# A change to a kernel

A Trainium2 kernel in raw Bass. Each change is traced through the code before it is run; then its result is given, and at the end why.

## The inputs

From the reference program:

~~~python
D_MODEL = 1024
BATCH = 1
SEQ = 512
DEPTH = 1
HG_HEADS = 4
HG_HEAD_K = 128
HG_HEAD_V = 128
HG_KEY = HG_HEADS * HG_HEAD_K
HG_VAL = HG_HEADS * HG_HEAD_V
GLA_HEADS = 4
GLA_HEAD_K = 64
GLA_HEAD_V = 128
GLA_KEY = GLA_HEADS * GLA_HEAD_K
GLA_VAL = GLA_HEADS * GLA_HEAD_V
GLA_GATE_RANK = 16
GLA_GATE_NORMALIZER = 16.0
MIX_WIDTH = HG_VAL + GLA_VAL
IN_SPLITS = (HG_KEY, HG_KEY, HG_VAL, HG_VAL, GLA_KEY, GLA_KEY, GLA_VAL, GLA_GATE_RANK, GLA_VAL)
IN_WIDTH = sum(IN_SPLITS)
CHUNK = 64
PEER_HEADS = 8
PEER_N_KEYS = 128
PEER_N_EXPERTS = PEER_N_KEYS * PEER_N_KEYS
PEER_QUERY_DIM = 256
PEER_HALF = PEER_QUERY_DIM // 2
PEER_TOPK = 16
PEER_BLOCK = 128
EPS = 1e-6
D_MIX = D_MODEL
HEAD_DIM = 64
RET_WIDTH = D_MIX // 2
SB_WIDTH = D_MIX - RET_WIDTH
N_RET_HEADS = RET_WIDTH // HEAD_DIM
N_SB_HEADS = SB_WIDTH // HEAD_DIM
RET_CHUNK = 128
SB_BLOCK = 128
ROPE_BASE = 10000.0
IN_COLS = 4 * RET_WIDTH + 3 * SB_WIDTH
N_KEYS = 128
N_EXPERTS = N_KEYS * N_KEYS
def setup_inputs(seed=0):
    out = dict(first_inputs(seed))
    for name, value in second_inputs(seed + 1).items():
        if name != "x":
            out[name + "_2"] = value
    return out
def setup_inputs(seed=0):
    import zlib
    import numpy as np
    out = dict(_drawn_inputs(seed))
    spreads = {}
    factors = {'hg_lower_logits': 3.486,
     'hg_norm_g': 2.736,
     'sb_q_gain_2': 2.977,
     'sb_k_gain_2': 3.081,
     'gla_norm_g': 3.164,
     'norm2_g': 2.691}
    for name, (base, spread) in spreads.items():
        noise = np.random.default_rng([zlib.crc32(name.encode()), seed]).standard_normal(out[name].shape)
        drawn = base * np.exp(spread * noise) if base else spread * noise
        out[name] = __import__('jax').numpy.asarray(drawn.astype(out[name].dtype))
    for name, factor in factors.items():
        out[name] = (out[name] * factor).astype(out[name].dtype)
    return out
~~~

## The kernel

This version passes the check below. Parts that the changes do not touch are left out, as marked.

~~~python
from contextlib import ExitStack
import numpy as np
import concourse.bass as bass
from concourse import mybir
F32 = mybir.dt.float32
BF16 = mybir.dt.bfloat16
U32 = mybir.dt.uint32
I32 = mybir.dt.int32
ALU = mybir.AluOpType
ACT = mybir.ActivationFunctionType
AX_X = mybir.AxisListType.X
P = 128
# ... lines 13 to 15 left out
NT = SEQ // P
# ... lines 17 to 19 left out
NH, TOPK, NKEY = 8, 16, 128
SLOTS = NH * TOPK
GATHERED = (0, 1)
DENSE = (2, 3)
ND = len(DENSE) * P
QUARTERS = 4
QA = NKEY // QUARTERS
UV = 4
BATCH = 4
BATCHES = ND // BATCH
WIDE = 16
# ... lines 31 to 40 left out
GROUPS = SLOTS // RING
# ... lines 42 to 129 left out
class Chain:
    def __init__(self, eng, sem):
        self.eng, self.sem, self.n = eng, sem, 0
    def __call__(self, ins, lag=0):
        self.n += 1
        ins.then_inc(self.sem, 1)
        if self.n > lag:
            self.eng.wait_ge(self.sem, self.n - lag)
# ... lines 138 to 140 left out
    def next(self, sem, by=1):
        self.n[sem.name] = self.n.get(sem.name, 0) + by
        self.eng.wait_ge(sem, self.n[sem.name])
def build(nc, a, out, mod_dram, x_dram, two_pi):
    with ExitStack() as ctx:
        def sb(name, cols, dt=F32):
            return ctx.enter_context(nc.sbuf_tensor(name, [P, cols], dt))[:, :]
        def sem(name):
            return ctx.enter_context(nc.semaphore(name))
# ... lines 150 to 157 left out
        big = sb("big", 64 * 256)
        wsec.append(big[:, 48 * 256:64 * 256].rearrange("p (k n) -> p k n", k=KC))
# ... lines 160 to 167 left out
        def part(base, at_kib, kib, dt=F32):
            v = base[:, int(at_kib * 256):int((at_kib + kib) * 256)]
            return v if dt == F32 else v.bitcast(dt)
        qT = part(big, 0, 12).rearrange("p (g n) -> p g n", g=6)
        kT = part(big, 12, 12).rearrange("p (g n) -> p g n", g=6)
        cum = part(big, 24, 12).rearrange("p (g n) -> p g n", g=6)
        v1 = part(big, 36, 16).rearrange("p (m t n) -> p m t n", m=2, t=NT)
        sg1 = modm[:, 0:4096].rearrange("p (m t n) -> p m t n", m=2, t=NT)
        NQK = len(IN_TILE) + 2
        qk = [part(big, 52 + 2 * n, 2) for n in range(6)] + [modm[:, 4096 + 512 * n:4608 + 512 * n] for n in range(3)]
# ... lines 178 to 186 left out
        keysT = part(big, 32, 8).rearrange("p (m n) -> p m n", m=16)
        qst = [part(big, 40 + 2 * b, 2) for b in range(2)]
        hn_, x_ = [v.rearrange("p t d -> p (t d)") for v in (hn, x)]
        scores = [part(big, 0, 8), part(hn_, 8, 8), part(big, 16, 8), part(big, 24, 8)]
        late_scores = part(big, 16, 16).rearrange("p (t n) -> p t n", t=2)
        onehot = part(modm, 16, 3, BF16)
        wide_onehot = part(x_, 8, 4, BF16)
        key_grid = part(modm, 16, 1, BF16).rearrange("p (k j) -> p k j", j=BATCH)
        row_at, row_to = part(modm, 16, 0.5), part(modm, 16.5, 0.5)
        cand = part(modm, 17, 0.5).rearrange("p (h n) -> p h n", h=2)
        place_no = part(modm, 19, 1, BF16).rearrange("p (k s) -> p k s", k=TOPK)
        ti = [part(big, 8, 1, U32), part(modm, 20, 1, U32), part(big, 44, 1, U32), part(big, 45, 1, U32)]
        tv = part(modm, 21, 0.25).rearrange("p (s k) -> p s k", k=TOPK)
        of_first, of_second = [part(modm, 21.25 + 0.25 * n, 0.25, BF16) for n in range(2)]
        tib = part(modm, 21.75, 0.5, BF16)
        octets, fours = [part(modm, 22.25 + 0.5 * n, 0.5, U32) for n in range(2)]
        row_no = part(modm, 23.25, 0.5)
        idf = part(modm, 22.25, 0.5)
        ur = [part(w_, 4 * b, 4) for b in range(4)] + [part(big, 4 * b, 4) for b in range(2)]
        vr = [part(w_, 16 + 4 * b, 4) for b in range(4)] + [part(big, 8 + 4 * b, 4) for b in range(2)]
        gates_ = part(big, 32, 32)
# ... lines 208 to 212 left out
        zg_ring = [hT[:, 3 + n, 0:ND] for n in range(4)] + [part(big, 16 + n, 1) for n in range(ZG - 4)]
        zg_first = [part(x_, n, 1) for n in range(EARLY - AHEAD)]
# ... lines 215 to 217 left out
        def zg_pair(e):
            n = e if e < len(zg_first) else (e - len(zg_first)) % ZG
            if e < len(zg_first):
                v = part(x_, n, 2).rearrange("p (e n) -> p e n", e=2)
            elif n < 4:
                v = hT[:, 3 + n:5 + n, 0:ND]
            else:
                v = part(big, 16 + n - 4, 2).rearrange("p (e n) -> p e n", e=2)
# ... lines 226 to 229 left out
        hot = [part(x_, 8 + 3 * b, 3, BF16).rearrange("p (r g a t) -> p r g a t", r=3, a=QA, t=BATCH) for b in range(2)]
        hot_one = part(x_, 14, 1, BF16).rearrange("p (g a t) -> p g a t", a=QA, t=BATCH)
        key_rows = part(x_, 15, 1, BF16).rearrange("p (g a t) -> p g a t", a=QA, t=BATCH)
        rest = part(x_, 14, 1)
# ... lines 234 to 238 left out
        rqT, rkT, sqT, skT = [part(big, 8 * n, 8).rearrange("p (g n) -> p g n", g=4) for n in range(4)]
        rv = part(big, 32, 8).rearrange("p (t n) -> p t n", t=NT)
        sv = part(big, 40, 8).rearrange("p (t n) -> p t n", t=NT)
        rg = part(big, 48, 8).rearrange("p (t n) -> p t n", t=NT)
        dec = [part(big, 56 + 2 * b, 2) for b in range(2)]
        sin = part(big, 60, 0.5).rearrange("p (t n) -> p t n", t=NT)
        nsin = part(big, 60.5, 0.5).rearrange("p (t n) -> p t n", t=NT)
        cos = part(big, 61, 0.5).rearrange("p (t n) -> p t n", t=NT)
        ang = part(big, 61.5, 0.5).rearrange("p (t n) -> p t n", t=NT)
        turn = part(big, 62, 0.5).rearrange("p (t n) -> p t n", t=NT)
        rt = [part(tmp, 2 * n, 2) for n in range(2)]
        sq = part(tmp, 4, 2)
        t3 = part(tmp, 6, 2)
        ab = [part(tmp, 2 * n, 2) for n in range(LOOK + 2)]
        z_bank = [ps[1], ps[4], ps[5]]
        stay = [part(big, 8 * n, 8).rearrange("p (j n) -> p j n", j=NT) for n in range(2)]
        wide_sq = part(tmp, 10, 2)
        near = [x_[:, b * 2048:(b + 1) * 2048].rearrange("p (j n) -> p j n", j=NT) for b in range(2)]
        ada_w = [v.rearrange("p (k n) -> p k n", k=2) for v in (x[:, 0, :], x[:, 1, :], x[:, 2, :], rows[:, 0, :], rows[:, 1, :])]
        stick_sq = [part(tmp, 8 + b, 1) for b in range(2)]
        ss_sticks = small[:, 160:192]
        pos = small[:, 200:204].bitcast(I32)
        posf = small[:, 204:208]
        freq = small[:, 208:240]
        iota = small[:, 240:256]
        ss = small[:, 0:32]
        var = small[:, 32:64]
        std = small[:, 64:96]
        rs = small[:, 96:128]
        nt_ = small[:, 128:160]
        a8, g8, c8 = [[small[:, n + RING * b:n + RING * (b + 1)] for b in range(2)] for n in (160, 168, 176)]
        ccol = sb("ccol", 64)
        lb = sb("lb", 64)
        lb3 = lb[:, 0:24].rearrange("p (r h) -> p r h", r=6)
        bg = lb[:, 32:34]
        keyno = sb("key_numbers", P)
        keyno16 = sb("key_numbers_16", P // 2).bitcast(BF16)
        top_ = sb("chosen", 1024)
        ia = [part(top_, 0, 0.5), part(big, 46, 0.5)]
        ib = [part(top_, 0.5, 0.5), part(big, 46.5, 0.5)]
# ... lines 279 to 284 stand in the diff
        ada_b = [part(tmp, 6 + 2 * b, 2) for b in range(2)]
        ada_sum = [part(top_, 2 * b, 2) for b in range(2)] + [x[:, 3, b * SEC:(b + 1) * SEC] for b in range(2)]
        mod_row = srow[0:1, 512:1024]
        def ada_bank(n):
            return ps[1] if n == ADA_LAST else ps[7]
        ones = sb("ones", P)
        c_top, c_dve, c_act = sem("choice_step"), sem("dve_step"), sem("act_step")
        c_spread, c_picks, c_first = sem("spread_step"), sem("picks_step"), sem("first_key_step")
        x_in = sem("x_landed")
        half_summed = sem("blocks_summed_by_half")
        cond_in = sem("conditions_landed")
        x_again = [sem(f"x_landed_again{b}") for b in range(2)]
        gain_in, ident_in = sem("first_gain_landed"), sem("identity_landed")
        cst_in = sem("constants_landed")
        keys_in = sem("keys_landed")
        row_in = sem("rows_landed")
        w_landed = [sem(f"w_landed{s}") for s in range(3)]
        dec_in = [sem(f"decay_landed{s}") for s in range(2)]
        ada_in = [sem(f"ada_w_landed{b}") for b in range(ADA_RING)]
        ada_row_in = [sem(f"ada_b_landed{b}") for b in range(2)]
        ada_zeroed, ada_used = sem("ada_b_zeroed"), sem("ada_w_used")
        pj_done = sem("projected")
        pj_free = [sem(f"projection_read{b}") for b in range(2)]
        tr_done = sem("transposed")
        tr_free = [sem(f"transposed_read{b}") for b in range(2)]
        src_ready = sem("to_transpose")
        ss_done = sem("squares_ready")
        heads_summed = sem("squares_of_head_summed")
        var_ready = sem("variance_ready")
        std_ready = sem("deviation_ready")
        act_to_dve = sem("act_to_dve")
        dve_to_act = sem("dve_to_act")
        x_ready = sem("x_ready")
        ex_sub = sem("exponents_ready")
        ex_done = sem("exponentials_ready")
        qk_ready = sem("decayed_ready")
        lev_done = sem("levels_scored")
        st_ready = sem("near_scores_ready")
        far_done = sem("far_scored")
        far_copied = sem("far_copied")
        pv_done = sem("values_summed")
        pv_used = sem("values_read")
        low_done = sem("low_rank_done")
        low_copied = sem("low_rank_copied")
        sc_done = sem("keys_scored")
        sc_used = sem("key_scores_copied")
        top_ready = sem("experts_chosen")
        u_in = [sem(f"u_landed{b}") for b in range(ROWS)]
        v_in = [sem(f"v_landed{b}") for b in range(ROWS)]
        u_free, v_free = sem("u_slots_free"), sem("v_slots_free")
        act_out, c8_ready = sem("gelu_ready"), sem("weights_of_group_ready")
        ada_done = sem("modulation_done")
        ada_copied = sem("modulation_copied")
        ada_stored = sem("modulation_stored")
        first_in = sem("first_shift_scale_and_gain_landed")
        mod_in, gate_in = sem("modulation_landed"), sem("last_gate_landed")
        z_done = sem("sticks_scored")
        z_used = sem("sticks_read")
        ln_ready = sem("softplus_ready")
        sp_ready = sem("stays_ready")
        ar_done = sem("stick_logs_summed")
        w_exp = sem("weights_raised")
        w_added = sem("own_logs_added")
# ... lines 348 to 353 stand in the diff
        ub_in = [sem(f"u_block_landed{b}") for b in range(UV)]
        vb_in = [sem(f"v_block_landed{b}") for b in range(UV)]
        blk_done, blk_gelu = sem("block_multiplied"), sem("block_gelu_ready")
        blk_ready, blk_summed = sem("block_weighed"), sem("block_summed")
        hit_ready, ga_ready = sem("second_keys_spread"), sem("first_keys_spread")
        hit_by_vector = sem("second_keys_spread_by_vector")
        ga_used, ga_copied = sem("gates_multiplied"), sem("gates_copied")
        out_ready = sem("out_ready")
        out_done = sem("out_stored")
        def cols(w, k):
            return [(w, s * SEC) for s in range(k)]
        w_in1 = a["w_in"]
        order = [(w_in1, at) for at in (0, 512, 1024, 2048, 2560, 1536, 3088)]
        order += cols(a["w_out"], 2) + 2 * cols(a["peer_w_q"], 4)
        order += [(a["w_in_2"], s * SEC) for s in (2, 6, 4, 5, 0, 1, 3)] + cols(a["w_out_2"], 2) + 2 * cols(a["peer_w_query_2"], 4)
        OUT_FIRST = (7, 17, 24)
        slot_of = [(n + (n > 16)) % 2 for n in range(len(order))]
        for first in (9, 26):
            slot_of[first:first + 8] = [(2, 1 - slot_of[first - 1], slot_of[first - 1])[n % 3] for n in range(8)]
        def tr_bank(n):
            return ps[(6 if 24 <= n < 28 else 2) + n % 2]
        def same_slot(n):
            return [m for m in range(n) if slot_of[m] == slot_of[n]]
        def outputs_through(n):
            return 4 * (n + 1) + (NT - 1 if n in OUT_FIRST else 0)
        layer_u = [a["peer_u"], a["peer_down_2"]]
        layer_v = [a["peer_v"], a["peer_up_2"]]
        layer_uT = [a["uT"], a["uT_2"]]
        layer_keys = [a["keysT"], a["keysT_2"]]
        block = ctx.enter_context(nc.Block())
        @block.sync
        def _(sp):
            def load_section(n):
                w, at = order[n]
                if same_slot(n):
                    sp.wait_ge(pj_done, outputs_through(same_slot(n)[-1]))
                sp.dma_start(wsec[slot_of[n]], w[:, at:at + SEC].rearrange("(k p) n -> p k n", p=P))\
                    .then_inc(w_landed[slot_of[n]], 16)
            def first_block(layer, e):
# ... lines 393 to 402 left out
            def set_x_aside(layer):
                sp.wait_ge(src_ready, 12 if layer == 0 else 40)
                for t in range(NT):
                    sp.dma_start(x_dram[t * P:(t + 1) * P, :], x[:, t, :]).then_inc(x_stored, 16)
            def expert_blocks(layer):
                for e in range(UV, EARLY + UV):
                    first_block(layer, e)
                for e in range(NKEY):
# ... lines 411 to 414 left out
                    if e == 16:
                        sp.wait_ge(blk_summed, layer * NKEY + len(zg_first))
                        sp.wait_ge(x_stored, 16 * NT * (layer + 1))
                        for t in GATHERED:
                            sp.dma_start(x[:, t, :], x_dram[t * P:(t + 1) * P, :]).then_inc(gathered_x_back, 16)
                    if e == X_BACK:
# ... lines 421 to 426 left out
                        for t in DENSE:
# ... lines 428 to 494 left out
            sp.wait_ge(u_free, len(GATHERED) * SLOTS)
            load_section(17)
            sp.wait_ge(v_free, len(GATHERED) * SLOTS)
# ... lines 498 to 535 left out
            for n, t in enumerate(DENSE):
# ... lines 537 to 540 left out
            sp.wait_ge(out_done, 16 * (len(GATHERED) + 2 * len(DENSE)))
        @block.tensor
        def _(pe):
# ... lines 544 to 564 left out
            def transpose4(blocks):
# ... lines 566 to 569 left out
                for b, s in enumerate(blocks):
# ... lines 571 to 618 left out
            def queries(layer):
# ... lines 620 to 633 left out
                for half, tokens in enumerate((slice(2 * P, 4 * P), slice(0, 2 * P))):
# ... lines 635 to 642 left out
                                                        start=k == 0, stop=k == KC - 1)
                            last.then_inc(pj_done, 1)
                            if m:
                                scores_of(m - 1, 1)
                            if m in (1, 3):
                                turn_tile(TURNS[2 + m // 2])
                scores_of(31, 0)
            def first_product(layer, e):
                at = layer * NKEY + e
                pe.wait_ge(ub_in[e % UV], 16 * (at // UV + 1))
                if e >= 2:
                    pe.wait_ge(blk_gelu, at - 1)
                for k in range(KC):
                    last = nc.tensor.matmul(ps[4 + e % 2][:, 0:ND], ub[e % UV][:, k, :], hT[:, k, ND:SEQ],
                                            start=k == 0, stop=k == KC - 1)
                last.then_inc(blk_done, 1)
            def second_product(layer, e):
                at = layer * NKEY + e
                pe.wait_ge(vb_in[e % UV], 16 * (at // UV + 1))
                pe.wait_ge(blk_ready, at + 1)
                for n in range(len(DENSE)):
                    for c in range(2):
                        last = nc.tensor.matmul(y_dense[n][:, c * 512:(c + 1) * 512], zg(e)[:, n * P:(n + 1) * P],
                                                vb[e % UV][:, c * 512:(c + 1) * 512], start=e == 0, stop=e == NKEY - 1)
                last.then_inc(blk_summed, 1)
            def last_products(layer):
                for n in range(len(DENSE)):
                    for c in range(2):
                        for e in range(NKEY - LAST, NKEY):
                            at = layer * NKEY + e
                            pe.wait_ge(vb_in[e % UV], 16 * (at // UV + 1))
                            pe.wait_ge(blk_ready, at + 1)
                            last = nc.tensor.matmul(y_dense[n][:, c * 512:(c + 1) * 512], zg(e)[:, n * P:(n + 1) * P],
                                                    vb[e % UV][:, c * 512:(c + 1) * 512], start=False, stop=e == NKEY - 1)
                        if (n, c) == (1, 1):
                            last.then_inc(blk_summed, LAST)
                        else:
                            last.then_inc(half_summed, 1)
                        if layer == 0 and (n, c) == (1, 0):
                            pe.wait_ge(ga_copied, QUARTERS * WIDES)
# ... lines 683 to 688 stand in the diff
            def gates_of_batch(layer, q, n):
                m = (layer * QUARTERS + q) * WIDES + n // 4
                if by_scalar(q, n):
                    pe.wait_ge(hit_ready, scalar_batches(layer, q, n + 1))
                else:
                    pe.wait_ge(hit_by_vector, vector_batches(layer, q, n + 1))
                if n % 4 == 0:
                    pe.wait_ge(ga_ready, m + 1)
                    if q == 0 and n < 8:
                        pe.wait_ge(picks_copied, len(DENSE) * (layer + 1))
                    else:
                        pe.wait_ge(ga_copied, m - 1)
                rows_of = "p (j k) -> p j k" if by_scalar(q, n) else "p (k j) -> p j k"
                hit = hits[n % HITS].rearrange(rows_of, j=BATCH)
                for j in range(BATCH):
                    t = n % 4 * BATCH + j
                    for r in range(3):
                        last = nc.tensor.matmul(ps[6 + n // 4 % 2][:, t * QA:(t + 1) * QA], hit[:, j, :],
                                                hot[n // 4 % 2][:, r, n % 4, :, j], start=r == 0, stop=r == 2)
                last.then_inc(ga_used, 1)
            def first_experts(layer):
                pe.wait_ge(sc_used, 32 * (layer + 1))
                for e in range(3):
                    first_product(layer, e)
                for n in range(len(DENSE)):
                    turn_picks(layer, n)
                for e in range(3, 8):
                    first_product(layer, e)
            def dense_experts(layer):
                for n in range(BATCHES):
                    gates_of_batch(layer, 0, n)
                    for e in range(blocks_before(n), blocks_before(n + 1)):
                        first_product(layer, e)
                for e in range(NKEY):
                    if EARLY <= e + AHEAD < NKEY:
                        first_product(layer, e + AHEAD)
                    if e < NKEY - LAST:
                        second_product(layer, e)
                    for n in range(batches_due(e - 1), batches_due(e)):
# ... lines 728 to 799 left out
            for h, (g, prt) in enumerate(of_group):
# ... lines 801 to 920 left out
        def _(act):
            seen, step, steps = Seen(act), Chain(act, c_act), Chain(act, c_spread)
# ... lines 923 to 930 left out
            def turned(dst):
# ... lines 932 to 934 left out
                nc.scalar.activation(dst, tr_bank(n).rearrange("p (c n) -> p c n", c=4), ACT.Copy).then_inc(tr_free[n % 2], 1)
# ... lines 936 to 946 left out
            def head_out(h, width, at, done, square=None, summed=0, of=ps[0]):
                act.wait_ge(pv_done, done)
                bank = of[:, 0:NT * width].rearrange("p (t n) -> p t n", t=NT)
# ... lines 950 to 966 left out
            def take(i):
# ... lines 968 to 975 left out
                elif s == 3:
                    dst = qT[:, 4 + c, :] if c < 2 else kT[:, 2 + c, :]
                    last = nc.scalar.activation(dst, bank, ACT.Copy, scale=64 ** -0.5 if c < 2 else 1.0)
# ... lines 979 to 1003 left out
            def exponentials(g, count):
                for _ in range(count):
# ... lines 1006 to 1098 left out
            def gate_exp(t):
                seen.next(dve_to_act)
                nc.scalar.activation(gate[:, t * SLOTS:(t + 1) * SLOTS], gate[:, t * SLOTS:(t + 1) * SLOTS], ACT.Exp)\
                    .then_inc(act_to_dve, 1)
            def copy_picks(layer, n):
                act.wait_ge(picks_turned, len(DENSE) * layer + n + 1)
# ... lines 1105 to 1114 left out
            def hit_batch(layer, q, n):
                at = (layer * QUARTERS + q) * BATCHES + n
                if n == 0:
                    act.wait_ge(picks_copied, len(DENSE) * (layer + 1))
# ... lines 1119 to 1135 left out
            def first_acts(layer):
                gate_exp(DENSE[0])
                gate_exp(DENSE[1])
                act.wait_ge(x_stored, 16 * NT * (layer + 1))
                for e in range(3):
                    block_gelu(layer, e)
                for n in range(len(DENSE)):
# ... lines 1143 to 1194 left out
            def tile_out(dst, t):
                bank, free = projected()
                nc.scalar.activation(dst[:, t, :], bank, ACT.Copy).then_inc(free, 1)
# ... lines 1198 to 1226 left out
            for dst in (sqT, skT):
                for t in range(NT):
# ... lines 1229 to 1231 left out
                    if t:
                        turned(dst[:, :, (t - 1) * P:t * P])
                turned(dst[:, :, 3 * P:4 * P])
            for dst in (rqT, rkT):
                for t in range(NT):
                    turned(dst[:, :, t * P:(t + 1) * P])
# ... lines 1238 to 1276 left out
        def _(dve):
            seen, step, chosen = Seen(dve), Chain(dve, c_dve), Chain(dve, c_top)
            picks, spreads = Chain(dve, c_picks), Chain(dve, c_first)
            n_out = [0]
            tt, ts, stt = nc.vector.tensor_tensor, nc.vector.tensor_scalar, nc.vector.scalar_tensor_tensor
            def spread(v, shape):
                while len(v.shape) < len(shape):
                    v = v.unsqueeze(len(v.shape))
                return v.to_broadcast(shape)
# ... lines 1286 to 1293 left out
            def rstd(n, count, at=0, sums=ss):
                c = slice(at, at + n)
                ts(var[:, c], sums[:, c], 1.0 / count, EPS, ALU.mult, ALU.add).then_inc(var_ready, 1)
# ... lines 1297 to 1325 left out
            step(tt(lb3[:, 0, :], lb3[:, 0, :], lb3[:, 2, :], ALU.subtract))
            tt(lb3[:, 1, :], lb3[:, 1, :], lb3[:, 2, :], ALU.subtract).then_inc(dve_to_act, 1)
# ... lines 1328 to 1354 left out
            for n in range(ADA_LAST):
# ... lines 1356 to 1361 left out
                if n == 5:
                    for c in range(2):
                        seen.next(act_to_dve)
                        step(stt(qk[4 + c], cum[:, 4 + c, :], 0.0, qk[4 + c], ALU.min, ALU.subtract))
# ... lines 1366 to 1388 left out
            for c in (5, 6, 7):
                step(tt(o2[:, :, c], o2[:, :, c - 1], T8[:, :, c - 1], ALU.subtract))
# ... lines 1391 to 1396 left out
            def exponents(g, l, e):
                s = spans[l]
                if s >= CHUNK:
# ... lines 1400 to 1404 left out
                    for r in range(2):
                        o = spread(ov[:, :, r, :], [P, m, k, CHUNK])
                        c = cv[:, :, r, :, :]
                        last = tt(ev[:, :, r, :, :], *((c, o) if r else (o, c)), ALU.subtract)
# ... lines 1409 to 1411 left out
                tt(ee, edge, ce, ALU.subtract)
                return tt(eo, co, edge, ALU.subtract)
# ... lines 1414 to 1466 left out
            for t in TURNS:
                hv, shape = by_head(hn[:, t, :], 8, P)
                step(tt(hv, hv, spread(rs[:, t * 8:t * 8 + 8], shape), ALU.mult))
                for m in range(2):
                    half = hn[:, t, m * 512:(m + 1) * 512]
                    g = srow[:, m * P:(m + 1) * P].unsqueeze(1).to_broadcast([P, 4, P])
# ... lines 1473 to 1490 left out
                v, lag = nc.vector, len(rows_) - 1
                for src, values, places in rows_:
                    step(v.max(values[:, 0:8], src), lag)
                yield
                for src, values, places in rows_:
                    step(v.max_index(places[:, 0:8], values[:, 0:8], src), lag)
                yield
                for src, values, places in rows_:
                    step(v.match_replace(src, values[:, 0:8], src, NEG), lag)
                yield
                for src, values, places in rows_:
                    step(v.max(values[:, 8:16], src), lag)
                if len(rows_) > 2:
                    yield
                for src, values, places in rows_:
                    step(v.max_index(places[:, 8:16], values[:, 8:16], src), lag)
            def all_done(step):
                step.eng.wait_ge(step.sem, step.n)
            def head_experts(t, p):
                step = chosen
                yield from top16(step, [(scores[t][:, (4 * p + m) * NKEY:(4 * p + m + 1) * NKEY], tv[:, m, :],
                                         ti[t][:, (4 * p + m) * TOPK:(4 * p + m + 1) * TOPK]) for m in range(4)])
                all_done(step)
                rows_ = tv.rearrange("p (h s) k -> p h s k", s=2)
                for i, count, wide, at in ((0, 1, 16, 0), (1, 3, 8, 16), (4, 4, 4, 40), (8, 8, 1, 56)):
                    shape = [P, 2, count, wide]
                    step(tt(cand[:, :, at:at + count * wide].rearrange("p h (i j) -> p h i j", j=wide),
                            rows_[:, :, 0, i:i + count].unsqueeze(3).to_broadcast(shape),
                            rows_[:, :, 1, 0:wide].unsqueeze(2).to_broadcast(shape), ALU.add), 3)
                yield
                at = [(2 * p + n) * TOPK for n in range(2)]
                all_done(step)
                yield from top16(step, [(cand[:, n, :], bv[t][:, at[n]:at[n] + TOPK], bp[t][:, at[n]:at[n] + TOPK])
                                        for n in range(2)])
                all_done(step)
            def numbers(t, h0, h1):
                step, count = picks, h1 - h0
                at, slots = h0 * TOPK, count * TOPK
                c = slice(at, at + slots)
# ... lines 1530 to 1536 stand in the diff
                step(ts(fours[:, c], bp[t][:, c], 2, None, ALU.logical_shift_right), 1)
                step(ts(row_no[:, c], octets[:, c], -1.0, 0.0, ALU.add, ALU.max))
                step(stt(row_no[:, c], fours[:, c], -6.0, row_no[:, c], ALU.add, ALU.max))
                step(stt(row_no[:, c], bp[t][:, c], -48.0, row_no[:, c], ALU.add, ALU.max))
                yield
                step(ts(row_at[:, c], row_no[:, c], 8.0, 8.0, ALU.mult, ALU.add), 1)
                step(ts(row_to[:, c], row_no[:, c], 4.0, 24.0, ALU.mult, ALU.add), 1)
# ... lines 1544 to 1553 stand in the diff
                            place_no.unsqueeze(2).to_broadcast(shape), ALU.is_equal))
                    oh4 = oh.rearrange("p (k j h) -> p k j h", k=TOPK, h=count)
                    step(tt(oh4, oh4, tib4[:, m].unsqueeze(2).to_broadcast([P, TOPK, TOPK, count]), ALU.mult))
                    for k in (8, 4, 2):
                        step(tt(oh[:, 0:k * slots], oh[:, 0:k * slots], oh[:, k * slots:2 * k * slots], ALU.add))
                    step(tt(dst[t % 2 if t in DENSE else 0][:, c], oh[:, 0:slots], oh[:, slots:2 * slots], ALU.add))
                    yield
            def gate_parts(t):
                g, v = gate[:, t * SLOTS:(t + 1) * SLOTS], bv[t].rearrange("p (h k) -> p h k", k=TOPK)
                for h0, h1 in ((0, EARLY_HEADS), (EARLY_HEADS, NH)) if t == 1 else ((0, NH),):
                    yield g[:, h0 * TOPK:h1 * TOPK].rearrange("p (k h) -> p h k", h=h1 - h0), v[:, h0:h1, :], slice(h0, h1)
            def start_gates(t):
                for g, v, h in gate_parts(t):
                    last = tt(g, v, v[:, :, 0:1].to_broadcast([P, h.stop - h.start, TOPK]), ALU.subtract)
                last.then_inc(dve_to_act, 1)
            def expert_rows(t):
                step = picks
                step(stt(idf, ia[0], float(NKEY), ib[0], ALU.mult, ALU.add))
                step(nc.vector.tensor_copy(idx[:, t * SLOTS:(t + 1) * SLOTS], idf))
                dve.sem_inc(top_ready, 1)
            def finish_gates(t):
                step = picks
                total, share = ss[:, 16:16 + NH], rs[:, 16:16 + NH]
                seen.next(act_to_dve)
                for g, v, h in gate_parts(t):
                    step(nc.vector.tensor_reduce(total[:, h], g, AX_X, ALU.add), 1)
                all_done(step)
                step(nc.vector.reciprocal(share, total))
                for g, v, h in gate_parts(t):
                    step(tt(g, g, spread(share[:, h], [P, h.stop - h.start, TOPK]), ALU.mult), 1)
                all_done(step)
                if t in DENSE:
                    dve.sem_inc(picks_ready, 1)
            def tile_experts(t):
                for p in range(4):
                    yield from head_experts(t, p)
                yield from numbers(t, 0, EARLY_HEADS)
                start_gates(t)
                yield from numbers(t, EARLY_HEADS, NH)
                expert_rows(t)
                finish_gates(t)
                yield
            def at_once(pieces):
                for _ in pieces:
                    pass
            def peer(layer):
                skip(32)
                step(nc.vector.tensor_copy(place_no, iota.unsqueeze(2).to_broadcast([P, TOPK, 32])))
                step(nc.vector.tensor_copy(keyno16, keyno))
                for p in range(4):
                    dve.wait_ge(sc_used, 32 * layer + 4 * (p + 1))
                    for t in DENSE:
                        at_once(head_experts(t, p))
                dve.wait_ge(x_stored, 16 * NT * (layer + 1))
                for t in DENSE:
                    start_gates(t)
                    at_once(numbers(t, 0, NH))
                for p in range(3):
                    dve.wait_ge(sc_used, 32 * layer + 16 + 4 * (p + 1))
                    at_once(head_experts(0, p))
                for t in DENSE:
                    finish_gates(t)
                dve.wait_ge(sc_used, 32 * (layer + 1))
# ... lines 1617 to 1622 stand in the diff
                for g in range(WIDE // BATCH):
                    spreads(nc.vector.tensor_copy(key_rows[:, g], spread(keyno[:, 0:QA], [P, QA, BATCH])), 3)
                spreads(nc.vector.tensor_copy(key_grid, spread(keyno16, [P, P, BATCH])), 4)
                dve.wait_ge(picks_copied, len(DENSE) * (layer + 1))
                for q in range(QUARTERS):
                    spreads(ts(first_no[q], iaT, float(-q * QA), None, ALU.add), 3)
                all_done(spreads)
                spreads(ts(second_no, nibT, -1.0, None, ALU.mult), 1)
                spreads(nc.vector.tensor_copy(g_part[:, 0, :], gT))
                spreads(tt(rest, gT, g_part[:, 0, :], ALU.subtract))
                spreads(nc.vector.tensor_copy(g_part[:, 1, :], rest))
                spreads(tt(rest, rest, g_part[:, 1, :], ALU.subtract))
                spreads(nc.vector.tensor_copy(g_part[:, 2, :], rest))
                def first_keys(q, m):
                    at = (layer * QUARTERS + q) * WIDES + m
                    c = slice(m * WIDE, (m + 1) * WIDE)
                    if at >= 2:
                        dve.wait_ge(ga_used, 4 * (at - 1))
                    shape = [P, WIDE // BATCH, QA, BATCH]
                    of_keys = lambda v: v.rearrange("p (g t) -> p g t", t=BATCH).unsqueeze(2).to_broadcast(shape)
                    spreads(tt(hot_one, key_rows, of_keys(first_no[q][:, c]), ALU.is_equal))
                    for r in range(3):
                        last = tt(hot[m % 2][:, r], hot_one, of_keys(g_part[:, r, c]), ALU.mult)
                    last.then_inc(ga_ready, 1)
                    dve.wait_ge(ga_ready, at + 1)
                def second_keys(n):
                    at = layer * QUARTERS * BATCHES + n
                    if at >= HITS:
                        dve.wait_ge(ga_used, at - HITS + 1)
                    tt(hits[n % HITS].rearrange("p (k j) -> p k j", j=BATCH), key_grid,
                       second_no[:, n * BATCH:(n + 1) * BATCH].unsqueeze(1).to_broadcast([P, P, BATCH]), ALU.is_equal)\
                        .then_inc(hit_by_vector, 1)
                def weigh_pair(e):
                    at = layer * NKEY + e
                    q, j = divmod(e, QA)
                    if j == 0:
                        dve.wait_ge(ga_copied, (layer * QUARTERS + q + 1) * WIDES)
                    dve.wait_ge(blk_gelu, at + 2)
                    z = zg_pair(e)
# ... lines 1662 to 1720 left out
                else:
                    run_unit(1, 4 * GROUPS - 1)
                    for n, t in enumerate(DENSE):
# ... lines 1724 to 1762 left out
            def add_rows(layer, g):
# ... lines 1764 to 1766 left out
                c = g // GROUPS * SLOTS + g % GROUPS * RING
# ... lines 1768 to 1802 left out
            def rotated(t):
                nonlocal n_rt
                bank, free, count = projected()
# ... lines 1806 to 1812 left out
                tt(r4, b4, cos[:, t, :].unsqueeze(1).unsqueeze(1).to_broadcast([P, 8, 2, 32]), ALU.mult)
                tt(t4[:, :, 0, :], b4[:, :, 1, :], nsin[:, t, :].unsqueeze(1).to_broadcast([P, 8, 32]), ALU.mult)
                tt(t4[:, :, 1, :], b4[:, :, 0, :], sin[:, t, :].unsqueeze(1).to_broadcast([P, 8, 32]), ALU.mult)\
                    .then_inc(free, 1)
                dve.wait_ge(free, count)
# ... lines 1818 to 1822 left out
            for m in range(2):
                for t in range(NT):
                    bank, free, count = projected()
# ... lines 1826 to 1833 left out
                    r3, shape = by_head(r, 8, 64)
                    tt(r3, by_head(bank, 8, 64)[0], spread(rs[:, 0:8], shape), ALU.mult).then_inc(free, 1)
                    dve.wait_ge(free, count)
                    g = srow[:, 512 + 64 * m:576 + 64 * m].unsqueeze(1).to_broadcast(shape)
# ... lines 1838 to 1854 left out
            def centred(t):
# ... lines 1856 to 1859 left out
                tt(rv_, rv_, spread(mean, rshape), ALU.subtract).then_inc(dve_to_act, 1)
# ... lines 1861 to 1869 left out
            for n in range(STICKS + LOOK + 1):
# ... lines 1871 to 1895 left out
                if n < STICKS:
                    h, j = n // NT, NT - 1 - n % NT
                    wd = SEQ - j * P
                    dve.wait_ge(ln_ready, n + 1)
                    if j == NT - 1:
                        if h >= 2:
                            dve.wait_ge(ar_done, NT * (h - 1))
                        else:
                            dve.wait_ge(z_done, STICKS + 1)
                    sv_ = stay[h % 2][:, j, j * P:SEQ]
                    z, l = z_bank[n % (LOOK + 1)][:, 0:wd], ab[n % (LOOK + 2)][:, 0:wd]
                    stt(sv_, z, 0.0, l, ALU.max, ALU.add).then_inc(sp_ready, 1)
                    stt(l, z, 0.0, l, ALU.min, ALU.subtract).then_inc(z_used, 1)
            stick_squares(6)
            stick_squares(7)
            dve.wait_ge(heads_summed, 8 + NT + 8)
            rstd(8 * NT, 64, 0, ss_sticks)
            for t in TURNS:
                sh, sshape = by_head(hn[:, t, 512:1024], 8, 64)
                step(tt(sh, sh, spread(rs[:, 8 * t:8 * t + 8], sshape), ALU.mult))
                tt(sh, sh, srow[:, 640:704].unsqueeze(1).to_broadcast(sshape), ALU.mult).then_inc(src_ready, 1)
            for t, s in OUT_ORDER:
                bank, free, count = projected()
                cs = slice(s * SEC, (s + 1) * SEC)
                step(tt(t3, bank, mod[:, 2, cs], ALU.mult))
                tt(x[:, t, cs], x[:, t, cs], t3, ALU.add).then_inc(free, 1)
                dve.wait_ge(free, count)
                if s == 1:
                    seen.next(ss_done)
                    rstd(1, D, t)
                    normed_tile(t, rows[:, 1, :], mod[:, 3, :])
            peer(1)
        @block.gpsimd
        def _(pool):
            for n in range(12):
                pool.wait_ge(ada_copied, n + 1)
                nc.gpsimd.dma_start(mod_dram[:, n * SEC:(n + 1) * SEC], mod_row).then_inc(ada_stored, 16)
            def fetch(table, ring, landed, free, at, t, g):
                for b in range(RING):
                    n = RING * at + b
                    if n >= ROWS:
                        pool.wait_ge(free, n - ROWS + 1)
# ... lines 1938 to 1944 stand in the diff
                    if kind == "u":
                        pool.wait_ge(top_ready, layer * len(GATHERED) + t + 1)
                        fetch(layer_u[layer], ur, u_in, u_free, at, t, g % GROUPS)
                    else:
                        fetch(layer_v[layer], vr, v_in, v_free, at, t, g % GROUPS)
_INPUTS = ["x", "norm1_g", "w_in", "hg_lower_logits", "hg_norm_g", "gla_w_gate_up", "gla_b_gate", "gla_norm_g", "w_out",
           "norm2_g", "peer_w_q", "peer_u", "peer_v", "norm_f_g", "c_2", "positions_2", "ada_w_2", "ada_b_2",
           "norm1_gain_2", "norm2_gain_2", "w_in_2", "ret_norm_gain_2", "sb_q_gain_2", "sb_k_gain_2", "sb_out_gain_2",
           "w_out_2", "peer_w_query_2", "peer_down_2", "peer_up_2"]
def kernel(**inputs):
    import concourse.bacc as bacc
    from concourse.bass_utils import run_bass_kernel_spmd
    consts, two_pi = constants()
    data = {}
    for name in _INPUTS:
        v = np.ascontiguousarray(inputs[name])
        if name != "norm_f_g" and name != "hg_lower_logits" and v.shape[0] == 1:
            v = v[0]
        data[name] = v
    for name, key in (("peer_sub_keys", "keysT"), ("peer_sub_keys_2", "keysT_2")):
        data[key] = np.ascontiguousarray(np.asarray(inputs[name])[0].transpose(3, 0, 1, 2).reshape(P, 16 * NKEY))
    for name, key in (("peer_u", "uT"), ("peer_down_2", "uT_2")):
        data[key] = np.ascontiguousarray(data[name].reshape(NKEY, NKEY, KC, P).transpose(3, 0, 2, 1).reshape(P, NKEY * D))
    data.update(consts)
    nc = bacc.Bacc("TRN2", target_bir_lowering=False, num_devices=1)
    aps = {k: nc.dram_tensor(f"in_{k}", v.shape, mybir.dt.from_np(v.dtype), kind="ExternalInput").ap() for k, v in data.items()}
    out = nc.dram_tensor("out_y", (SEQ, D), F32, kind="ExternalOutput").ap()
    mod_dram = nc.dram_tensor("modulation", (1, 6 * D), F32, kind="Internal").ap()
    x_dram = nc.dram_tensor("x_aside", (SEQ, D), F32, kind="Internal").ap()
    build(nc, aps, out, mod_dram, x_dram, two_pi)
    r = run_bass_kernel_spmd(nc, [{f"in_{k}": v for k, v in data.items()}], core_ids=[0])
    return r.results[0]["out_y"].reshape(1, SEQ, D)
~~~

## The check

Each version is built for the chip and then run in the instruction-level simulator with its race detector on. The run must end, and the outputs must be finite and agree with the reference within bounds. A version can fail by a data race, a semaphore race, a deadlock, NaN or inf, wrong values, a read of memory that it has not written, or a refusal by the build. The simulator fills memory that was never written with NaN and refuses most reads of bytes that still belong to an earlier tile.

## Change 1, to the kernel above

~~~diff
--- before.py
+++ after.py
@@ -279,6 +279,8 @@
         bv = [part(big, 9, 0.5)] + [part(top_, 1 + 0.5 * (b % 2), 0.5) for b in (0, 1, 0)]
         bp = [part(big, 9.5, 0.5, U32)] + [part(top_, 2 + 0.5 * (b % 2), 0.5, U32) for b in (0, 1, 0)]
         gT = part(top_, 3, 1)
+        pool_first, pool_second = [part(big, 16 + 0.25 * n, 0.25, BF16) for n in range(2)]
+        pool_tib, pool_onehot = part(big, 16.5, 0.5, BF16), part(x_, 12, 4, BF16)
         y_dense = [psum[:, n * D:(n + 1) * D] for n in range(len(DENSE))]
         sticks = lev_[:, 0:3 * P].rearrange("p (m n) -> p m n", m=3)
         later_keys = lev_[:, 3 * P:4 * P]
@@ -348,6 +350,8 @@
         wt_ready = sem("weights_ready")
         later_ready = sem("later_keys_ready")
         picks_ready = sem("dense_picks_ready")
+        places_ready, numbers_ready = sem("places_of_dense_tile_ready"), sem("numbers_of_dense_tile_ready")
+        c_numbers = sem("numbers_step")
         picks_turned = sem("dense_picks_turned")
         picks_copied = sem("dense_picks_copied")
         x_stored, x_back, gathered_x_back = sem("x_stored"), sem("x_back"), sem("gathered_x_back")
@@ -683,6 +687,8 @@
                             transpose_tile(0)
             def turn_picks(layer, n):
                 pe.wait_ge(picks_ready, len(DENSE) * layer + n + 1)
+                if n == 0:
+                    pe.wait_ge(numbers_ready, layer + 1)
                 for r, v in enumerate((ia[n], ib[n], gate[:, DENSE[n] * SLOTS:(DENSE[n] + 1) * SLOTS])):
                     last = nc.tensor.transpose(ps[6 + n][:, r * P:(r + 1) * P], v, ident)
                 last.then_inc(picks_turned, 1)
@@ -1530,7 +1536,8 @@
                 by_place = lambda v: v[:, c].rearrange("p (k h) -> p h k", h=count)
                 by_head_ = lambda v: v[:, c].rearrange("p (h k) -> p h k", h=count)
                 oh = (wide_onehot if count == NH else onehot)[:, 0:slots * TOPK]
-                tib4 = tib[:, 2 * at:2 * (at + slots)].rearrange("p (m k h) -> p m k h", m=2, h=count)
+                of_1, of_2, numbers_of = (pool_first, pool_second, pool_tib) if t == DENSE[0] else (of_first, of_second, tib)
+                tib4 = numbers_of[:, 2 * at:2 * (at + slots)].rearrange("p (m k h) -> p m k h", m=2, h=count)
                 of_ti = ti[t][:, 2 * at:2 * (at + slots)].rearrange("p (h m k) -> p m k h", h=count, m=2)
                 step(nc.vector.tensor_copy(tib4, of_ti), 1)
                 step(ts(octets[:, c], bp[t][:, c], 3, None, ALU.logical_shift_right), 1)
@@ -1544,10 +1551,13 @@
                 step(stt(row_at[:, c], row_no[:, c], 16.0, row_at[:, c], ALU.mult, ALU.min), 1)
                 step(stt(row_to[:, c], row_no[:, c], 48.0, row_to[:, c], ALU.add, ALU.min))
                 step(tt(row_at[:, c], row_at[:, c], row_to[:, c], ALU.min), 1)
-                step(nc.vector.tensor_copy(by_place(of_first), by_head_(row_no)))
-                step(tt(by_place(of_second), by_head_(bp[t]), by_head_(row_at), ALU.subtract))
+                step(nc.vector.tensor_copy(by_place(of_1), by_head_(row_no)))
+                step(tt(by_place(of_2), by_head_(bp[t]), by_head_(row_at), ALU.subtract))
+                if t == DENSE[0]:
+                    dve.sem_inc(places_ready, 1)
+                    return
                 yield
-                for m, (of, dst) in enumerate(((of_first, ia), (of_second, ib))):
+                for m, (of, dst) in enumerate(((of_1, ia), (of_2, ib))):
                     shape = [P, TOPK, slots // 32, 32]
                     step(tt(oh.rearrange("p (k r s) -> p k r s", k=TOPK, s=32),
                             of[:, c].rearrange("p (r s) -> p r s", s=32).unsqueeze(1).to_broadcast(shape),
@@ -1617,6 +1627,7 @@
                 at_once(head_experts(0, 3))
                 start_gates(0)
                 dve.wait_ge(picks_turned, len(DENSE) * (layer + 1))
+                dve.wait_ge(numbers_ready, layer + 1)
                 at_once(numbers(0, 0, NH))
                 expert_rows(0)
                 finish_gates(0)
@@ -1938,7 +1949,25 @@
                     c = t * SLOTS + g * RING + b
                     nc.gpsimd.indirect_dma_start(ring[n % ROWS], None, table, bass.IndirectOffsetOnAxis(idx[:, c:c + 1], 0))\
                         .then_inc(landed[n % ROWS], 16)
+            def dense_numbers(layer):
+                add, step, slots = nc.gpsimd.tensor_tensor, Chain(pool, c_numbers), SLOTS
+                step.n = layer * 12
+                tib4 = pool_tib.rearrange("p (m k h) -> p m k h", m=2, h=NH)
+                pool.wait_ge(x_stored, 16 * NT * (layer + 1))
+                pool.wait_ge(places_ready, layer + 1)
+                for m, (of, dst) in enumerate(((pool_first, ia[0]), (pool_second, ib[0]))):
+                    shape, oh = [P, TOPK, slots // 32, 32], pool_onehot
+                    step(add(oh.rearrange("p (k r s) -> p k r s", k=TOPK, s=32),
+                             of.rearrange("p (r s) -> p r s", s=32).unsqueeze(1).to_broadcast(shape),
+                             place_no.unsqueeze(2).to_broadcast(shape), ALU.is_equal))
+                    oh4 = oh.rearrange("p (k j h) -> p k j h", k=TOPK, h=NH)
+                    step(add(oh4, oh4, tib4[:, m].unsqueeze(2).to_broadcast([P, TOPK, TOPK, NH]), ALU.mult))
+                    for k in (8, 4, 2):
+                        step(add(oh[:, 0:k * slots], oh[:, 0:k * slots], oh[:, k * slots:2 * k * slots], ALU.add))
+                    step(add(dst, oh[:, 0:slots], oh[:, slots:2 * slots], ALU.add))
+                pool.sem_inc(numbers_ready, 1)
             for layer in range(2):
+                dense_numbers(layer)
                 for n in range(4 * GROUPS):
                     kind, g = unit(n)
                     t, at = g // GROUPS, layer * 2 * GROUPS + g
~~~

### Trace

1. The hunks in order.
 - Allocation: `pool_first` big 16–16.25 KiB, `pool_second` 16.25–16.5, `pool_tib` 16.5–17, `pool_onehot` x_ 12–16.
 - Three semaphores: `places_ready`, `numbers_ready`, `c_numbers`.
 - `turn_picks`: for n == 0 the PE also waits `numbers_ready`.
 - `numbers`: tile 2 writes the pool buffers, then signals and returns early.
 - `peer`: DVE waits `numbers_ready` before `numbers(0, 0, NH)`.
 - Pool: `dense_numbers(layer)` before each layer's fetches.

2. Sizes and shapes. `pool_first` is 0.25 KiB, that is 128 bf16, equal to SLOTS. `pool_tib` is 256 bf16, equal to 2·128. `pool_onehot` is 4 KiB, that is 2048 bf16, equal to 16·128. The one-hot view is [P,16,4,32]. `pool_first` as (r s) with unsqueeze(1) gives [P,16,4,32]. `place_no` is [P,16,32] (16·32 bf16 = 1 KiB), and unsqueeze(2) gives the same shape. `oh4` is [P,16,16,8], and `tib4[:, m].unsqueeze(2)` is [P,16,1→16,8]. The folds use k = 8, 4, 2, so 1024, 512 and 256 elements, and the final add makes 128 into `ia[0]` or `ib[0]`, each 0.5 KiB of fp32. This is the same arithmetic as the DVE loop with c = 0:128, so the shapes agree.

3. Values. Is bf16 still enough? The places are at most 15, key numbers at most 127, and each sum over the places has one nonzero term. bf16 holds these integers exactly, and the destination is fp32. Layout: `by_place(of_1)` writes in (k h) order, and `oh4` reads (k j h) with h fastest. That matches.

4. Operands for Pool: all are SBUF, none PSUM, and each has a partition dim and at most three more. The Trainium skill's GPSIMD page names elementwise `tensor_tensor` as ordinary work on native partitions, with fp32 computation. It does not say whether `is_equal` is among the operations there; nothing printed forbids it. A small doubt stays.

5. Pool steps among themselves. The GPSIMD page warns that consecutive Pool instructions are no barrier between cores. `step` uses lag 0: `then_inc(c_numbers, 1)` and `wait_ge(n)`. Per m there are 1 + 1 + 3 + 1 = 6 increments, 12 per layer. Layer 0 waits 1 to 12. Layer 1 starts at `step.n = layer * 12`, so waits run 13 to 24. `pool.sem_inc(numbers_ready, 1)` follows the wait for 12 or 24, so `ib[0]` has landed. The in-place multiply and the folds have disjoint or identical operands. Only Pool increments `c_numbers`, so no other increment can meet the wait.

6. The DVE producer. For t = 2 the writes are the `tib4` copy (lag 1), the place arithmetic, then `by_place(of_1)` and `by_place(of_2)` at lag 0. The last lag-0 wait requires all `picks` increments so far, the `tib4` copy included. `dve.sem_inc(places_ready, 1)` comes after it, so the sequencer increment is safe. `return` in the generator just ends `at_once`. Tile 3 then reuses `octets`, `row_no` and `row_at`; they are finished, and Pool reads none of them. Tile 3 writes `of_first`, `tib`, `wide_onehot` (x_ 8–12) and `ia[1]` (big 46): no overlap with Pool.

7. Is big 16–17 free when DVE writes it? It lies in `scores[2]` (big 16–24). DVE reads it in `head_experts(2, p)` for p = 0..3, each ending in `all_done(step)`, before `numbers`. The scalar engine's copies of the dense half precede the 16 increments of `sc_used`. The `queries` loop takes tokens 2P:4P first, and the second half has `scores[0]` at big 0–8 and `scores[1]` in hn. The copy lines are left out, but DVE already treats the dense scores as complete at 16.

8. Could the gelu ring hit big 16–17 while Pool reads? Ring entries with n ≥ 4 sit at `part(big, 16 + n - 4, ...)`. Before `turn_picks`, `first_experts` issues only products 0, 1, 2. Those gelus fill `zg_first` in x_ or, at worst, hT entries. Products 3 onward follow `pe.wait_ge(numbers_ready, layer + 1)` on the PE queue, and their gelus need `blk_done`. Closed by that wait.

9. Is x_ 12–16 free? It is x tile 3. Pool waits `x_stored` at 64·(layer+1), the full total of four DMAs per layer, so the shared count is unambiguous. Earlier writers of x come before the store through `src_ready`. Later, `hot[1]` (x_ 11–14), `hot_one` and `rest` (14–15) and `key_rows` (15–16) are written by DVE. The first, `key_rows`, comes after the hunk with `dve.wait_ge(numbers_ready, layer + 1)`. SP's return of x at e == 16 touches tiles 0 and 1; tiles 2 and 3 return at X_BACK, once dense work is running. `zg_first` ends by x_ 8 if it avoids `wide_onehot` and `hot`; its length is in left-out lines.

10. `place_no`, modm 19–20. It is written at the head of `peer` with a lag-0 step before `places_ready`. Until `numbers_ready`, DVE writes `row_at`/`row_to` (16–17), `cand` (17), `tv` (21) and later offsets; `onehot` is 3 KiB and stops at 19. Layer 1 rewrites `place_no` only after DVE's layer 0 wait.

11. `ia[0]`, `ib[0]` (top_ 0–1). Pool writes; who else? DVE's `numbers(0)` writes them after `picks_turned` and `numbers_ready`. The PE transposes read after `numbers_ready`, for n == 0; n == 1 reads `ia[1]`, ordered by `picks_ready` 2. `bv` and `bp` start at top_ 1 and 2, and `gT` at 3. In layer 1, old reads in `expert_rows` were DVE steps waited before `places_ready` 2. No gap found.

12. Deadlock? PE waits on Pool, Pool on `x_stored` (SP) and `places_ready` (DVE). Before `places_ready`, DVE waits `sc_used` up to 16 and `x_stored`, neither needing `turn_picks`. In layer 0 Pool first finishes 12 stores behind `ada_copied`. Could the last modulation come after the dense picks? Its bank is `ps[1]`, within `y_dense` (banks 0–3), which points to earlier; the exact place is in left-out lines. In layer 1 Pool finishes layer 0's fetches first, and those are consumed by layer 0. The layer's fetches need `top_ready`, from `expert_rows(0)`, after `picks_turned`, so putting `dense_numbers` ahead closes no cycle. The shared DVE–GpSimd port blocks one instruction at a time and only costs time.

13. Weighing. No fault stands. The riskiest new access is Pool's write of `pool_onehot` over x tile 3 and the later DVE `key_rows`; `pool.wait_ge(x_stored, ...)` closes one side and `dve.wait_ge(numbers_ready, layer + 1)` the other. Remaining doubt lies in `is_equal` on Pool and the unseen place of the last modulation. The forecast is a pass.

Verdict before the run: it passes the check (chance of passing: 82 in 100).

### Result

The version was refused by the build.

~~~text
AssertionError: tensor_tensor on nc.gpsimd: is_equal with in0 dt.bfloat16, in1 dt.bfloat16 and out dt.bfloat16 has no Pool-engine datapath: with a floating-point out the Pool engine runs only pow, or add, subtract and mult on floating-point inputs (neuron-cc: NCC_IBIR766 "the Pool engine only supports pow/add/subtract/mult for float TensorTensor", or NCC_IXCG966 / NCC_IXCG083 when in0 is a 32- or 64-bit integer); use nc.vector.tensor_tensor
  line 2003, in kernel: build(nc, aps, out, mod_dram, x_dram, two_pi)
  line 1939, in build: @block.gpsimd
  line 1970, in _: dense_numbers(layer)
  line 1960, in dense_numbers: step(add(oh.rearrange("p (k r s) -> p k r s", k=TOPK, s=32),
~~~

## Trying a fix

The build refuses the first Pool instruction of `dense_numbers`: `add` is `nc.gpsimd.tensor_tensor`, called with `ALU.is_equal` on `pool_first` and `place_no`, both bf16, into bf16 `pool_onehot`. For a floating-point output the message leaves Pool only pow, add, subtract and mult. Change 1 set this off by moving the comparison from `nc.vector` to Pool. The loop makes the same slip for `pool_second`; its multiply and folds are within the list. Step 4 of the trace met the question, but let the operation stand. A repair on the vector engine must form both one-hots before `places_ready`, and leave Pool the products and sums. The single `pool_onehot` would be overwritten, so a second 4 KiB buffer is needed. Big 20 to 24 KiB lies in `scores[2]`, spent by then. Pool's step count falls to five for each `m`, ten per layer.

~~~diff
--- before.py
+++ after.py
@@ -281,5 +281,6 @@
         gT = part(top_, 3, 1)
         pool_first, pool_second = [part(big, 16 + 0.25 * n, 0.25, BF16) for n in range(2)]
-        pool_tib, pool_onehot = part(big, 16.5, 0.5, BF16), part(x_, 12, 4, BF16)
+        pool_tib = part(big, 16.5, 0.5, BF16)
+        pool_onehots = [part(x_, 12, 4, BF16), part(big, 20, 4, BF16)]
         y_dense = [psum[:, n * D:(n + 1) * D] for n in range(len(DENSE))]
         sticks = lev_[:, 0:3 * P].rearrange("p (m n) -> p m n", m=3)
@@ -1555,4 +1556,9 @@
                 step(tt(by_place(of_2), by_head_(bp[t]), by_head_(row_at), ALU.subtract))
                 if t == DENSE[0]:
+                    shape = [P, TOPK, slots // 32, 32]
+                    for of, oh in zip((of_1, of_2), pool_onehots):
+                        step(tt(oh.rearrange("p (k r s) -> p k r s", k=TOPK, s=32),
+                                of[:, c].rearrange("p (r s) -> p r s", s=32).unsqueeze(1).to_broadcast(shape),
+                                place_no.unsqueeze(2).to_broadcast(shape), ALU.is_equal))
                     dve.sem_inc(places_ready, 1)
                     return
@@ -1952,13 +1958,9 @@
             def dense_numbers(layer):
                 add, step, slots = nc.gpsimd.tensor_tensor, Chain(pool, c_numbers), SLOTS
-                step.n = layer * 12
+                step.n = layer * 10
                 tib4 = pool_tib.rearrange("p (m k h) -> p m k h", m=2, h=NH)
                 pool.wait_ge(x_stored, 16 * NT * (layer + 1))
                 pool.wait_ge(places_ready, layer + 1)
-                for m, (of, dst) in enumerate(((pool_first, ia[0]), (pool_second, ib[0]))):
-                    shape, oh = [P, TOPK, slots // 32, 32], pool_onehot
-                    step(add(oh.rearrange("p (k r s) -> p k r s", k=TOPK, s=32),
-                             of.rearrange("p (r s) -> p r s", s=32).unsqueeze(1).to_broadcast(shape),
-                             place_no.unsqueeze(2).to_broadcast(shape), ALU.is_equal))
+                for m, (oh, dst) in enumerate(zip(pool_onehots, (ia[0], ib[0]))):
                     oh4 = oh.rearrange("p (k j h) -> p k j h", k=TOPK, h=NH)
                     step(add(oh4, oh4, tib4[:, m].unsqueeze(2).to_broadcast([P, TOPK, TOPK, NH]), ALU.mult))
~~~

Pool keeps only mult and add with floating-point inputs and outputs, so the refusal should go. Both comparisons finish before `places_ready`, and vector waits for `numbers_ready` before the next layer reuses the buffers. Pool waits for counts 1 to 10, then 11 to 20. The new risk is the buffer at big 20: its scores are spent, and the gelu ring comes only after `turn_picks`, but left-out lines may place something else there. A pass is likely. Chance of passing: 82 in 100.

The patched version passed the check.

The run confirms that the build accepts the remaining Pool operations and that the check finds no fault in the patched version, which was not run on a chip. The patch cures the fault. It gives up two of Pool's twelve steps per layer, and Pool's first product now waits for both comparisons. That both one-hots must be formed before `places_ready`, and that "a second 4 KiB buffer is needed", is too strong: with a further signal from Pool, the vector engine could refill one buffer after Pool's last read of it.

## Why change 1 failed

The rule that decides the case comes from the build's message; it limits what Pool's `tensor_tensor` may do when its output is floating-point, and a comparison lies outside it. Before the change these lines were protected by their engine: the same comparison ran through `nc.vector.tensor_tensor`, which the message itself names as the replacement.

On a chip. The build refuses this version, so no program exists and nothing reaches a chip.

The trace in hindsight. Step 4 is the one that went wrong. It raised the right question, whether `is_equal` is among the operations Pool has, and closed it with "nothing printed forbids it. A small doubt stays." That closes a legality check on the absence of a rule, which assumes that Pool's `tensor_tensor` takes every operation that the vector engine's takes.

The rule itself was not printed before the run, so the code alone could not settle the question. It did show a comparison on `BF16` data moved to another engine, which was reason to keep the question open. Step 2 checked only shapes and arithmetic against the vector loop.

Step 13 says "No fault stands", which the refusal shows to be false; it lists the doubt but ranks the write over x tile 3 as the riskiest access, above an operation whose legality was still open. The count of 12 increments per layer in step 5 is right for the failing version; the patched version has 10.

To carry over. When elementwise work moves from the vector engine to Pool, check every operation against its dtypes: by the build's rule, a `tensor_tensor` with a floating-point output there may only be pow, or add, subtract and mult on floating-point inputs, so a `tensor_tensor` comparison with such an output cannot run on Pool; the message names `nc.vector.tensor_tensor` for it.
